# A change to a kernel

A Trainium2 kernel in Tile for eight cores. Each change is traced through the code before it is run; then its result is given, and at the end why.

## The inputs

From the reference program:

~~~python
D_MODEL = 1024
BATCH = 1
SEQ = 4096
DEPTH = 1
D_MIX = D_MODEL
D_POOL = D_MIX // 4
POOL_WINDOWS = (2, 4, 8, 16)
N_POOL_GROUPS = len(POOL_WINDOWS)
POOL_GROUP = D_POOL // N_POOL_GROUPS
D_RWKV = D_MIX - D_POOL
HEAD_SIZE = 64
N_RWKV_HEADS = D_RWKV // HEAD_SIZE
D_DECAY_LORA = 64
D_AAA_LORA = 64
D_GATE_LORA = 128
D_RWKV_IN = 3 * D_RWKV + D_DECAY_LORA + D_AAA_LORA + D_GATE_LORA
D_IN = D_POOL + D_RWKV_IN
N_GROUPS = 4
EXPERTS_PER_GROUP = 8
N_EXPERTS = N_GROUPS * EXPERTS_PER_GROUP
TOP_K = 2
D_EXPERT = D_MODEL // 4
ROW_BLOCK = 128
LN_EPS = 1e-5
LNX_EPS = 64e-5
DEEPNORM_ALPHA = (2.0 * DEPTH) ** 0.25
DEEPNORM_BETA = (8.0 * DEPTH) ** -0.25
kernel_name = "hybrid_pool_rwkv7_hiermoe_deepnorm"
~~~

The reference program's inputs, by name, type and shape, before any split over the cores:

~~~text
x: bfloat16 [1, 4096, 1024]
w_in: bfloat16 [1, 1024, 2816]
pool_w: bfloat16 [1, 4, 64, 64]
pool_scale: bfloat16 [1, 256]
mu_shift: bfloat16 [1, 2560]
w0: bfloat16 [1, 768]
w_up: bfloat16 [1, 64, 768]
a0: bfloat16 [1, 768]
a_up: bfloat16 [1, 64, 768]
g_up: bfloat16 [1, 128, 768]
k_k: bfloat16 [1, 768]
k_a: bfloat16 [1, 768]
r_k: bfloat16 [1, 12, 64]
lnx_g: bfloat16 [1, 768]
lnx_b: bfloat16 [1, 768]
w_out: bfloat16 [1, 1024, 1024]
ln1_g: bfloat16 [1, 1024]
ln1_b: bfloat16 [1, 1024]
router_group: bfloat16 [1, 1024, 4]
router_group_b: bfloat16 [1, 4]
router_expert: bfloat16 [1, 1024, 32]
router_expert_b: bfloat16 [1, 32]
exp_gate: bfloat16 [1, 32, 1024, 256]
exp_up: bfloat16 [1, 32, 1024, 256]
exp_down: bfloat16 [1, 32, 256, 1024]
ln2_g: bfloat16 [1, 1024]
ln2_b: bfloat16 [1, 1024]
~~~

## The kernel

This version passes the check below. Parts that the changes do not touch are left out, as marked.

~~~python
import math
from concourse import mybir
import concourse.bass as bass
from concourse.bass import IndirectOffsetOnAxis
from concourse.kernels.custom_comms.mesh import tile_mesh_allgather_device, tile_mesh_alltoall_device
from concourse.replica_groups import get_cc_xor_peer_info
F32 = mybir.dt.float32
BF = mybir.dt.bfloat16
I32 = mybir.dt.int32
U32 = mybir.dt.uint32
ALU = mybir.AluOpType
ACT = mybir.ActivationFunctionType
RG = [list(range(8))]
NOSYNC = mybir.DependencyInfo(mybir.DependencyClass.NoSync, mybir.DependencyReason.DATA)
T = 512
NT = 4
HALO = 16
TH = T + HALO
NP = 6
C = 64
NCH = T // C
ALPHA = 2.0 ** 0.25
GD = math.exp(-0.5)
CAP = 208
NB = 13
GS = 2
NBF = 36
LN_EPS = 1e-5
LNX_EPS = 64e-5
BIG = 100000.0
def input_shard_spec():
    return {}
def kernel(tc, ins, outs):
    nc = tc.nc
    V, S, G, PE, SY = nc.vector, nc.scalar, nc.gpsimd, nc.tensor, nc.sync
    x, out = ins["x"], outs[0]
    pid = nc.partition_id()
    snd = nc.dram_tensor("snd", [8 * CAP, 1024], BF)
    rcv = nc.dram_tensor("rcv", [8 * CAP, 1024], BF)
    ret = nc.dram_tensor("ret", [8 * CAP, 1024], BF)
    back = nc.dram_tensor("back", [8 * CAP, 1024], BF)
    def mm(o, l, r, start=True, stop=True):
        PE.matmul(o, lhsT=l, rhs=r, start=start, stop=stop)
    def act(o, i, f, bias=None, scale=None):
        kw = {}
        if bias is not None:
            kw["bias"] = bias
        if scale is not None:
            kw["scale"] = scale
        S.activation(o, i, f, **kw)
    def tt(o, a, b, op, eng=None):
        (eng or V).tensor_tensor(o, a, b, op=op)
    ctx_pools = []
    def pool(name, bufs=1, **kw):
        p = tc.tile_pool(name=name, bufs=bufs, **kw)
        ctx_pools.append(p)
        return p.__enter__()
    cst = pool("cst")
    big = pool("bigp", bufs=1)
    ps = pool("ps", bufs=2, space=bass.MemoryType.PSUM)
    wtp = pool("wtp")
    n_keep = len(ctx_pools)
    BANKS = {"one": 4, "pe": 2, "sc": 2}
    turn = ["one", "sc", "one", "pe", "one", "sc", "one", "pe"]
    def bank(tag):
        return ps.tile([128, 512], F32, tag=tag, bufs=BANKS[tag], name="p1")
    def p1():
        turn.append(turn.pop(0))
        return bank(turn[-1])
    pi = cst.tile([128, 1], I32, name="pi")
    G.iota(pi[:], pattern=[[0, 1]], base=0, channel_multiplier=1)
    pf = cst.tile([128, 1], F32, name="pf")
    V.tensor_copy(pf[:], pi[:])
    ident = cst.tile([128, 128], BF, name="ident")
    G.memset(ident[:], 0.0)
    G.affine_select(ident[:], ident[:], pattern=[[-1, 128]], compare_op=ALU.not_equal, fill=1.0, base=0, channel_multiplier=1)
    idp = cst.tile([128, 64], BF, name="idp")
    V.tensor_copy(idp[0:64, :], ident[0:64, 0:64])
    V.tensor_copy(idp[64:128, :], ident[64:128, 64:128])
    cmat = cst.tile([128, 64], BF, name="cmat")
    V.tensor_scalar(cmat[:], idp[:], -1.0 / 64.0, None, op0=ALU.add)
    bones = cst.tile([128, 128], BF, name="bones")
# ... lines 83 to 85 left out
    bones64 = cst.tile([128, 128], BF, name="bones64")
    V.tensor_scalar(bones64[:], bones[:], 1.0 / 64.0, None, op0=ALU.mult)
    ones = cst.tile([128, 128], BF, name="ones")
    V.memset(ones[:], 1.0)
    ti = cst.tile([128, 64], I32, name="ti")
    G.iota(ti[0:64, :], pattern=[[0, 64]], base=0, channel_multiplier=1)
    G.iota(ti[64:128, :], pattern=[[0, 64]], base=0, channel_multiplier=1)
    si = cst.tile([128, 64], I32, name="si")
    G.iota(si[:], pattern=[[1, 64]], base=0, channel_multiplier=0)
    xo_i = cst.tile([128, 64], I32, name="xo_i")
    tt(xo_i[:], ti[:], si[:], ALU.bitwise_xor)
    xo = cst.tile([128, 64], F32, name="xo")
    V.tensor_copy(xo[:], xo_i[:])
    tf = cst.tile([128, 64], F32, name="tf")
    V.tensor_copy(tf[:], ti[:])
    sf = cst.tile([128, 64], F32, name="sf")
    V.tensor_copy(sf[:], si[:])
    m_up = cst.tile([128, 64], BF, name="m_up")
    tt(m_up[:], tf[:], sf[:], ALU.is_lt)
    m_upi = cst.tile([128, 64], BF, name="m_upi")
    tt(m_upi[:], tf[:], sf[:], ALU.is_le)
    m_lo = cst.tile([128, 64], F32, name="m_lo")
    tt(m_lo[:], tf[:], sf[:], ALU.is_gt)
    m_upn = cst.tile([128, 64], BF, name="m_upn")
    V.tensor_scalar(m_upn[:], m_up[:], -1.0, None, op0=ALU.mult)
    m_upin = cst.tile([128, 64], BF, name="m_upin")
    V.tensor_scalar(m_upin[:], m_upi[:], -1.0, None, op0=ALU.mult)
    idn = cst.tile([128, 64], BF, name="idn")
    V.tensor_scalar(idn[:], idp[:], -1.0, None, op0=ALU.mult)
    lvh = {}
    t1s = [cst.tile([128, 64], F32, name=f"lt{i}") for i in range(2)]
    for b in (1, 2, 4, 8, 16, 32):
        m = cst.tile([128, 256], BF, name=f"lv{b}")
        t1 = t1s[b in (1, 4, 16)]
# ... lines 120 to 126 left out
        th = cst.tile([128, 32], BF, name=f"th{b}")
# ... lines 128 to 130 left out
    m1Th = cst.tile([128, 256], BF, name="m1Th")
# ... lines 132 to 134 left out
    smask = cst.tile([128, T], F32, name="smask")
    V.memset(smask[:], 1.0)
    V.memset(smask[:].rearrange("p (c t) -> p c t", t=C)[:, :, 0:1], 0.0)
    tri = cst.tile([128, 128], BF, name="tri")
    G.memset(tri[:], 1.0)
    G.affine_select(tri[:], tri[:], pattern=[[1, 128]], compare_op=ALU.is_gt, fill=0.0, base=0, channel_multiplier=-1)
    flg8 = cst.tile([128, 8], F32, name="flg8")
    V.memset(flg8[:], 1.0)
    V.memset(flg8[:, 0:1], 0.0)
    flag = cst.tile([128, 1], F32, name="flag")
    V.tensor_copy(flag[:], flg8[:, bass.ds(pid, 1)])
    i8_i = cst.tile([128, 8], I32, name="i8_i")
    G.iota(i8_i[:], pattern=[[1, 8]], base=0, channel_multiplier=0)
    i8 = cst.tile([128, 8], F32, name="i8")
    V.tensor_copy(i8[:], i8_i[:])
    i8m = cst.tile([128, 8], F32, name="i8m")
    V.tensor_scalar(i8m[:], i8[:], -16.0, None, op0=ALU.add)
    on8 = cst.tile([128, 8], F32, name="on8")
    V.memset(on8[:], 1.0)
    vb_i = cst.tile([128, NBF], I32, name="vb_i")
    G.iota(vb_i[:], pattern=[[128, NBF]], base=0, channel_multiplier=1)
    vb = cst.tile([128, NBF], F32, name="vb")
    V.tensor_copy(vb[:], vb_i[:])
    alf = cst.tile([128, 128], F32, name="alf")
    V.tensor_scalar(alf[:], ident[:], ALPHA, None, op0=ALU.mult)
    alh = cst.tile([128, 128], BF, name="alh")
    V.tensor_copy(alh[:], alf[:])
    all_ = cst.tile([128, 128], BF, name="all_")
    tt(all_[:], alf[:], alh[:], ALU.subtract)
    def bc(m, n=NCH):
        return m[:].unsqueeze(1).to_broadcast([128, n, 64])
    up = pool("up", bufs=3)
    wpool = pool("wpool")
    fp = pool("fp", bufs=1)
    xtok_ = [up.tile([128, 2, 1024], BF, name="xtok", tag="Xs", bufs=2) for _ in range(2)]
    for i in range(2):
        SY.dma_start(out=xtok_[i][:], in_=x[0, bass.ds(pid * T + i * 256, 256), :].rearrange("(a p) n -> p a n", p=128))
    xh = up.tile([HALO, 1024], BF, name="xh", tag="W2", bufs=4)
    SY.dma_start(out=xh[:], in_=x[0, bass.ds((pid * T + (4096 - HALO)) % 4096, HALO), :])
    pblk = cst.tile([64, 128], BF, name="pblk")
# ... lines 175 to 180 left out
        S.dma_start(out=pblk[r0:r0 + n, :], in_=src.rearrange("(a b) -> a b", b=128))
# ... lines 182 to 184 left out
    NCHK = 2816 // 256
    wt = [None] * NCHK
    order = [10, 1, 4, 7, 2, 5, 8, 3, 6, 9, 0]
    lw = cst.tile([128, 768], BF, name="lw")
    gup = cst.tile([128, 768], BF, name="gup")
    for n_, j in enumerate(order):
        wt[j] = wtp.tile([128, 8, 256], BF, name="wt", tag="wt", bufs=4)
# ... lines 192 to 196 left out
    def wcol(ft):
        j, o = ft // 2, (ft % 2) * 128
        return lambda k: wt[j][:, k, o:o + 128]
    pwb = cst.tile([128, 2, 128], BF, name="pwb")
# ... lines 201 to 203 left out
        S.dma_start(out=pwb[h0:h0 + 64, g // 2, h0:h0 + 64], in_=ins["pool_w"][0, g])
# ... lines 205 to 207 left out
    prm = cst.tile([128, 64], F32, name="prm")
    V.tensor_copy(prm[:], ptb[:, 0:64])
    omu = cst.tile([128, 20], F32, name="omu")
    V.tensor_scalar(omu[:], prm[:, 0:20], -1.0, 1.0, op0=ALU.mult, op1=ALU.add)
    omka = cst.tile([128, 6], F32, name="omka")
    V.tensor_scalar(omka[:], prm[:, prow["k_a"]:prow["k_a"] + 6], -1.0, 1.0, op0=ALU.mult, op1=ALU.add)
    def par(nm, i):
        return prm[:, prow[nm] + i:prow[nm] + i + 1]
    bonesR = cst.tile([128, NP, 128], BF, name="bonesR")
    for i in range(NP):
        V.tensor_scalar(bonesR[:, i, :], bones[:], par("r_k", i), None, op0=ALU.mult)
    cbias = cst.tile([128, 4], F32, name="cbias")
# ... lines 220 to 223 left out
    xT = wpool.tile([128, 8, TH], BF, name="xT")
# ... lines 225 to 238 left out
    zp = pool("zp", bufs=3)
    def project(ft, pk=None):
        w = wcol(ft)
        pz = [(pk or p1)(), (pk or p1)()]
        for hf in range(2):
            for k in range(8):
                mm(pz[hf][:, 0:264], w(k), xT[:, k, hf * 264:(hf + 1) * 264], start=(k == 0), stop=(k == 7))
        return pz
    def shifted(ft, dst, pk=None):
        pz = project(ft, pk)
        r = ft - 2
        zs = zp.tile([128, TH + 2], BF, name="zs")
        V.memset(zs[:, 0:1], 0.0)
        for hf in range(2):
            o = hf * 264
            act(zs[:, 1 + o:265 + o], pz[hf][:, 0:264], ACT.Copy, scale=prm[:, r:r + 1])
            V.scalar_tensor_tensor(dst[:, o:o + 264], pz[hf][:, 0:264], omu[:, r:r + 1], zs[:, o:o + 264], op0=ALU.mult, op1=ALU.add)
    poolT = big.tile([128, 2, T], BF, name="poolT")
    lz = zp.tile([128, TH], BF, name="lz", tag="lz", bufs=1)
    shifted(20, lz[:])
    lact = wpool.tile([128, T], BF, name="lact")
    sigs = [S.activation(lact[0:64, :], lz[0:64, HALO:], ACT.Tanh)]
    V.tensor_copy(lact[64:128, :], lz[64:128, HALO:])
    gz = zp.tile([128, TH], BF, name="gz", tag="lz", bufs=1)
    shifted(21, gz[:])
    gact = wpool.tile([128, T], BF, name="gact")
    sigs.append(S.activation(gact[:], gz[:, HALO:], ACT.Sigmoid))
    sigw, siga = [], []
    for p_ in range(NP):
# ... lines 268 to 270 left out
        sw = wpool.tile([128, T], BF, name=f"sw{p_}")
# ... lines 272 to 275 left out
        a_ = wpool.tile([128, T], BF, name=f"sa{p_}")
# ... lines 277 to 280 left out
    for i in sigs:
        tc.add_manual_dep(pre.ins, i.ins.name, NOSYNC, reason="the sigmoids use the table set before")
    def exp(o, i, f, **kw):
        i_ = S.activation(o, i, f, **kw)
        tc.add_manual_dep(i_.ins, pre.ins.name, NOSYNC, reason="uses the table set that holds both Exp and Ln")
    RqP = [big.tile([128, T], BF, name=f"RqP{i}") for i in range(NP)]
    Y0 = [big.tile([128, T], BF, name=f"Y0{i}") for i in range(NP)]
    G1 = [big.tile([128, T], BF, name=f"G1{i}") for i in range(NP)]
    G2 = [big.tile([128, T], BF, name=f"G2{i}") for i in range(NP)]
    pay = big.tile([128, NP, 128], BF, name="pay")
    def c3(ap):
        return ap.rearrange("p (c t) -> p c t", t=C)
    HS = (slice(0, 64), slice(64, 128))
    def units(o, l, r, start=True, stop=True):
        for c in range(NCH):
            for hs in HS:
                mm(o(hs, c), l(hs, c), r(hs, c), start=start, stop=stop)
    def us(t, w=64):
        return lambda hs, c: t[hs, c * w:(c + 1) * w]
    def us3(t, lo=0):
        return lambda hs, c: t[hs, c, lo:lo + 64]
    def halfq(q, b, bit):
        return q[:].rearrange("p (m w s) -> p m w s", w=2, s=b)[:, :, bit, :]
    def halfv(t, b, bit):
        return t[:].rearrange("p c (n w s) -> p (c n) w s", w=2, s=b)[:, :, bit, :]
    def cmp3(ap, b):
        return ap[:, 0:256].rearrange("p (m s) -> p m s", s=b)
    def c3x(q):
        return q[:].rearrange("p (c t) -> p c t", t=128)
    class St:
        pass
    def ew(p_, pew):
        s = St()
        def ftile(nm, dt=BF, n=T, bufs=1):
            return fp.tile([128, n], dt, name=nm, tag=nm, bufs=bufs)
# ... lines 316 to 326 left out
        cum = ftile("cum", F32)
        V.tensor_tensor_scan(cum[:], smask[:], sw[:], 0.0, op0=ALU.mult, op1=ALU.add)
        wb = fp.tile([128, NCH, C + 1], BF, name="wb", tag="wb")
# ... lines 330 to 335 left out
        kk = ftile("kk")
# ... lines 337 to 342 left out
        lnf = ftile("lnf", F32)
# ... lines 344 to 380 left out
    def utile(nm, w=64, bufs=2):
        return up.tile([128, NCH, w], BF, name=nm, tag=nm, bufs=bufs)
    def chain(s, p_, g):
        pp = p_ % GS
        def gram(l, r, mask, nm, pool_mask=False, bufs=2):
            q = bank("one")
            units(us(q), us(l), us(r))
            o = utile(nm, bufs=bufs)
            if pool_mask:
                act(o[:], c3(q[:]), ACT.Copy)
                tt(o[:], o[:], bc(mask), ALU.mult, G)
            else:
                tt(o[:], c3(q[:]), bc(mask), ALU.mult)
            return o
        NT_ = gram(s.Bn, s.Kt, m_upn, "NT_")
        q = bank("one")
        units(us(q), us(s.Kt), us(s.Bn))
        N1 = up.tile([128, 256], BF, name="N1", tag="N1", bufs=2)
# ... lines 399 to 404 left out
        P1 = up.tile([128, 256], BF, name="P1", tag="P1", bufs=2)
# ... lines 406 to 409 left out
        RH = utile("RH", 128)
        Vc, Bt, ktk = utile("Vc", bufs=4), utile("Bt", bufs=4), utile("ktk", bufs=4)
        def tokmajor(src, rhs, dst3):
            q = bank("one")
            units(us(q), us(src), lambda hs, c: rhs[hs, :])
            act(dst3, c3(q[:]), ACT.Copy)
        akT = rbT = rkT = None
        for li, b in enumerate((2, 4, 8, 16, 32)):
            X = Xz[b][pp]
# ... lines 419 to 444 left out
            elif li == 3:
                q = bank("one")
                units(us(q), us3(akT), us3(Vc))
                act(RH[:, :, 64:128], c3(q[:]), ACT.Copy)
            yield
        W2 = utile("W2", 128, 4)
        for hf in range(2):
            q = bank("one")
            qv = c3x(q)
            for c in range(4):
                for hs in HS:
                    mm(qv[hs, c, :], Pm[hs, hf * 4 + c, :], RH[hs, hf * 4 + c, :])
            act(W2[:, hf * 4:hf * 4 + 4, :], qv, ACT.Copy)
        yield
        q = bank("one")
        for c in range(NCH):
            for hs in HS:
                o = q[hs, c * 64:(c + 1) * 64]
                mm(o, idp[hs, :], idp[hs, :], start=True, stop=False)
                mm(o, W2[hs, c, 0:64], Bt[hs, c, :], start=False, stop=True)
        GT = utile("GT", bufs=4)
        act(GT[:], c3(q[:]), ACT.Copy)
        yield
        q = bank("one")
        for c in range(NCH):
            for hs in HS:
                o = q[hs, c * 64:(c + 1) * 64]
                mm(o, idp[hs, :], s.Rt[hs, c * 64:(c + 1) * 64], start=True, stop=False)
                mm(o, W2[hs, c, 0:64], rbT[hs, c, :], start=False, stop=True)
        Rq = up.tile([128, T], BF, name="Rq", tag="Rq", bufs=4)
        act(Rq[:], q[:], ACT.Copy)
        s.W2, s.GT, s.Bt, s.ktk, s.Vc, s.Rq, s.rbT, s.rkT = W2, GT, Bt, ktk, Vc, Rq, rbT, rkT
        yield
    def state_chain(ss, g):
        Xs = up.tile([128, NCH + 1, GS, 128], BF, name="Xs", tag="Xs", bufs=2)
        G.tensor_copy(Xs[:, 0, :, 0:64], bc(idp, GS))
        G.memset(Xs[:, 0, :, 64:128], 0.0)
        for c in range(NCH):
            q = bank("sc")
            qv = q[:, 0:GS * 128].rearrange("p (a n) -> p a n", n=128)
            for pp in range(GS):
                s = ss[pp]
                for hs in HS:
                    mm(qv[hs, pp, 64:128], s.Bt[hs, c, :], s.W2[hs, c, 64:128], start=True, stop=False)
                    mm(qv[hs, pp, 64:128], s.ktk[hs, c, :], s.Vc[hs, c, :], start=False, stop=False)
                    mm(qv[hs, pp, 64:128], s.GT[hs, c, :], Xs[hs, c, pp, 64:128], start=False, stop=True)
                    mm(qv[hs, pp, 0:64], s.GT[hs, c, :], Xs[hs, c, pp, 0:64])
            tt(Xs[:, c + 1, :, :], qv, dCg[g][:, :, c:c + 1].to_broadcast([128, GS, 128]), ALU.mult)
            yield
        for pp in range(GS):
            s = ss[pp]
            p_ = g * GS + pp
            q = bank("sc")
            units(us(q), lambda hs, c: Xs[hs, c, pp, 0:64], us(s.Rq))
            act(RqP[p_][:], q[:], ACT.Copy)
            yield
            q = bank("sc")
            for c in range(NCH):
                for hs in HS:
                    o = q[hs, c * 64:(c + 1) * 64]
                    mm(o, s.W2[hs, c, 64:128], s.rbT[hs, c, :], start=True, stop=False)
                    mm(o, s.Vc[hs, c, :], s.rkT[hs, c, :], start=False, stop=False)
                    mm(o, Xs[hs, c, pp, 64:128], s.Rq[hs, c * 64:(c + 1) * 64], start=False, stop=True)
            act(Y0[p_][:], q[:], ACT.Copy)
            yield
        q = bank("sc")
        for pp in range(GS):
            for hs in HS:
                mm(q[hs, pp * 64:(pp + 1) * 64], Xs[hs, NCH, pp, 0:64], idp[hs, :])
        act(pay[:, g * GS:g * GS + GS, 0:64], q[:, 0:GS * 64].rearrange("p (a n) -> p a n", n=64), ACT.Copy)
        G.tensor_copy(pay[:, g * GS:g * GS + GS, 64:128], Xs[:, NCH, :, 64:128])
    NEB = 4
    NG = NP // GS
    dCg = [fp.tile([128, GS, NCH], F32, name=f"dCg{g}") for g in range(NG)]
    Xz = {}
    for b in (2, 4, 8, 16, 32):
        Xz[b] = [up.tile([128, NCH, 64], BF, name=f"X{b}_{i}", bufs=1) for i in range(GS)]
        for i in range(GS):
            G.tensor_copy(Xz[b][i][:], bc(idp))
    def lockstep(gens):
        out_ = [None] * len(gens)
        live = list(range(len(gens)))
        while live:
            for i in list(live):
                try:
                    v = next(gens[i])
                    out_[i] = v if v is not None else out_[i]
                except StopIteration:
                    live.remove(i)
        return out_
    zt = wpool.tile([128, 1024], BF, name="zt")
    G.memset(zt[:], 0.0)
    def ew_group(g, res):
        for i in range(GS):
            for v in ew(g * GS + i, p1 if g == 0 else (lambda: bank("pe"))):
                yield
            res.append(v)
    def chain_group(g, ss):
        gens = [chain(ss[i], g * GS + i, g) for i in range(GS)]
        while gens:
            for q_ in list(gens):
                if next(q_, 1) == 1:
                    gens.remove(q_)
            yield
    def trace(*streams):
        live = [[g_, n, 0.0] for g_, n in streams]
        while live:
            for st in list(live):
                st[2] += st[1]
                while st[2] >= 1:
                    st[2] -= 1
                    if next(st[0], 1) == 1:
                        live.remove(st)
                        break
    def zero_fill():
        V.tensor_scalar(zt[:, 0:1], RqP[1][:, 0:1], 0.0, None, op0=ALU.mult)
        for buf in (snd, ret):
            bv = buf[:].rearrange("(r p) n -> p r n", p=128)
            SY.dma_start(out=bv, in_=zt[:].unsqueeze(1).to_broadcast([128, 8 * CAP // 128, 1024]))
        yield
    s0, s1, s2 = [], [], []
    trace((ew_group(0, s0), 1))
    trace((chain_group(0, s0), 1), (ew_group(1, s1), 1.3))
    trace((state_chain(s0, 0), 1), (chain_group(1, s1), 1), (ew_group(2, s2), 1.3))
    trace((state_chain(s1, 1), 1), (chain_group(2, s2), 1), (zero_fill(), 1))
    trace((state_chain(s2, 2), 1))
    winv = cst.tile([128, 2, 16], F32, name="winv")
    wfull = cst.tile([128, 2], F32, name="wfull")
    for g in range(4):
        V.memset(wfull[(g % 2) * 64:(g % 2) * 64 + 64, g // 2:g // 2 + 1], 1.0 / (2 << g))
    cnt_i = cst.tile([128, 16], I32, name="cnt_i")
    G.iota(cnt_i[:], pattern=[[1, 16]], base=1, channel_multiplier=0)
    cntf = cst.tile([128, 16], F32, name="cntf")
    V.tensor_copy(cntf[:], cnt_i[:])
    cinv = cst.tile([128, 16], F32, name="cinv")
    V.reciprocal(cinv[:], cntf[:])
    dinv = cst.tile([128, 16], F32, name="dinv")
    omf = cst.tile([128, 1], F32, name="omf")
    V.tensor_scalar(omf[:], flag[:], -1.0, 1.0, op0=ALU.mult, op1=ALU.add)
    for j in range(2):
        V.tensor_scalar(dinv[:], cinv[:], wfull[:, j:j + 1], wfull[:, j:j + 1], op0=ALU.max, op1=ALU.subtract)
        V.tensor_scalar(winv[:, j, :], dinv[:], omf[:], wfull[:, j:j + 1], op0=ALU.mult, op1=ALU.add)
    for j in range(2):
        pz = project(j)
        z0 = fp.tile([128, TH], F32, name="pz0", tag="cum")
        for hf in range(2):
            act(z0[:, hf * 264:(hf + 1) * 264], pz[hf][:, 0:264], ACT.Copy)
        s2 = fp.tile([128, TH], F32, name="ps2", tag="ps2")
        tt(s2[:, 1:], z0[:, 1:], z0[:, :TH - 1], ALU.add, G)
        dm = fp.tile([128, T], F32, name="dm", tag="lnf")
        hA, hB = slice(0, 64), slice(64, 128)
        s4 = fp.tile([128, TH], F32, name="ps4", tag="ps4")
        if j == 0:
            tt(s4[hB, 3:], s2[hB, 3:], s2[hB, 1:TH - 2], ALU.add, G)
            G.tensor_copy(s4[hA, HALO:], s2[hA, HALO:])
            fin_sum = s4
        else:
            tt(s4[:, 3:], s2[:, 3:], s2[:, 1:TH - 2], ALU.add, G)
            s8 = zp.tile([128, TH], F32, name="ps8", bufs=1)
            tt(s8[:, 7:], s4[:, 7:], s4[:, 3:TH - 4], ALU.add, G)
            fin_sum = s2
            tt(s2[hB, 15:], s8[hB, 15:], s8[hB, 7:TH - 8], ALU.add, G)
            G.tensor_copy(s2[hA, HALO:], s8[hA, HALO:])
        V.tensor_scalar(dm[:], fin_sum[:, HALO:], wfull[:, j:j + 1], None, op0=ALU.mult)
        tt(dm[:, 0:16], fin_sum[:, HALO:2 * HALO], winv[:, j, :], ALU.mult)
        db = fp.tile([128, T], BF, name="db", tag="kk")
        tt(db[:], dm[:], z0[:, HALO:], ALU.subtract)
        q = p1()
        mm(q[:], pwb[:, j, :], db[:])
        act(poolT[:, j, :], q[:], ACT.Copy, scale=par("pool_scale", j))
    for pl in reversed(ctx_pools[n_keep:]):
        pl.__exit__(None, None, None)
    del ctx_pools[n_keep:]
    wp2 = pool("wp2", reuse_waits="tile")
    wE = pool("wE", reuse_waits="tile")
    wpo = pool("wpo", reuse_waits="tile")
    fq = pool("fq", bufs=1, reuse_waits="tile")
    rt = wp2.tile([128, 8, 36], BF, name="rt")
    rbias = wp2.tile([128, 36], BF, name="rbias")
    lng = wp2.tile([128, 4, 1024], BF, name="lng")
    h = wp2.tile([128, NT, 1024], BF, name="h")
    wg = wE.tile([128, 4, 8, 512], BF, name="wg")
    wd = wE.tile([128, 4, 2, 1024], BF, name="wd")
    wo_ = []
    for j in range(4):
        w_ = wtp.tile([128, 8, 256], BF, name="wt", tag="wt", bufs=4)
        wv = w_[:].rearrange("p k n -> p (k n)").rearrange("p (k n) -> p k n", n=1024)
        SY.dma_start(out=wv, in_=ins["w_out"][0].rearrange("(k p) n -> p k n", p=128)[:, 2 * j:2 * j + 2, :])
        wo_.append(wv)
    xt2 = wpo.tile([128, NT, 1024], BF, name="xt2")
    rwT = wpo.tile([128, 6, T], BF, name="rwT")
    mixT = [poolT[:, 0, :], poolT[:, 1, :]] + [rwT[:, i, :] for i in range(6)]
    gath = fq.tile([128, 8, NP * 128], BF, name="gath")
    tile_mesh_allgather_device(tc, gath[:], pay[:].rearrange("p a n -> p (a n)"), "R p f -> S p R f", replica_groups=RG)
    g4 = gath[:].rearrange("p r (a n) -> p r a n", n=128)
    G.tensor_copy(xt2[:, :, 0:1], gath[:, 0:4, 0:1])
    G.tensor_copy(lng[:, :, 0:1], gath[:, 0:4, 0:1])
    G.tensor_copy(wg[:, :, 0, 0:512:256], gath[:, 0:4, 0:2])
    G.tensor_copy(wd[:, :, 0, 0:1], gath[:, 0:4, 0:1])
    G.tensor_copy(rt[:, 0, 0:8:4], gath[:, 0, 0:2])
    SY.dma_start(out=xt2[:], in_=x[0, bass.ds(pid * T, T), :].rearrange("(a p) n -> p a n", p=128))
    S.dma_start(out=rt[:, :, 0:4], in_=ins["router_group"][0].rearrange("(k p) n -> p k n", p=128))
    S.dma_start(out=rt[:, :, 4:36], in_=ins["router_expert"][0].rearrange("(k p) n -> p k n", p=128))
    S.dma_start(out=rbias[:, 0:4], in_=ins["router_group_b"][0].partition_broadcast(128))
    S.dma_start(out=rbias[:, 4:36], in_=ins["router_expert_b"][0].partition_broadcast(128))
    for i, nm in enumerate(("ln1_g", "ln1_b", "ln2_g", "ln2_b")):
        S.dma_start(out=lng[:, i, :], in_=ins[nm][0].partition_broadcast(128))
    for xx in range(4):
        e = pid + 8 * xx
        SY.dma_start(out=wg[:, xx, :, 0:256], in_=ins["exp_gate"][0, bass.ds(e, 1)].rearrange("o (k p) n -> p (o k) n", p=128))
        SY.dma_start(out=wg[:, xx, :, 256:512], in_=ins["exp_up"][0, bass.ds(e, 1)].rearrange("o (k p) n -> p (o k) n", p=128))
        SY.dma_start(out=wd[:, xx, :, :], in_=ins["exp_down"][0, bass.ds(e, 1)].rearrange("o (k p) n -> p (o k) n", p=128))
    Sall = fq.tile([128, 8, NP * 64], BF, name="Sall")
    V.memset(Sall[:, 0, :], 0.0)
    V.tensor_copy(Sall[:, 1, :].rearrange("p (a n) -> p a n", n=64), g4[:, 0, :, 64:128])
    for q_ in range(1, 7):
        q = p1()
        for p_ in range(NP):
            for hs in HS:
                mm(q[hs, p_ * 64:(p_ + 1) * 64], g4[hs, q_, p_, 0:64], Sall[hs, q_, p_ * 64:(p_ + 1) * 64])
        tt(Sall[:, q_ + 1, :].rearrange("p (a n) -> p a n", n=64), q[:, 0:384].rearrange("p (a n) -> p a n", n=64),
           g4[:, q_, :, 64:128], ALU.add)
    Sin = fq.tile([128, NP * 64], BF, name="Sin")
    V.tensor_copy(Sin[:], Sall[:, bass.ds(pid, 1), :].rearrange("p o n -> p (o n)"))
    for p_ in range(NP):
        q = p1()
        for hs in HS:
            mm(q[hs, :], Sin[hs, p_ * 64:(p_ + 1) * 64], RqP[p_][hs, :])
        yc = fq.tile([128, T], BF, bufs=3, name="yc", tag="yc")
        tt(yc[:], q[:], Y0[p_][:], ALU.add)
        sq = fq.tile([128, T], BF, bufs=3, name="sq", tag="sq")
        act(sq[:], yc[:], ACT.Square)
        pv = p1()
        mm(pv[:], bones64[:], sq[:])
        rs = fq.tile([128, T], BF, bufs=3, name="rs", tag="rs")
        lv = fq.tile([128, T], F32, bufs=3, name="lv", tag="lv")
        exp(lv[:], pv[:], ACT.Ln, bias=cbias[:, 1:2])
        exp(rs[:], lv[:], ACT.Exp, scale=-0.5)
        t1 = fq.tile([128, T], BF, bufs=3, name="t1", tag="t1")
        tt(t1[:], yc[:], G1[p_][:], ALU.mult)
        tt(t1[:], t1[:], rs[:], ALU.mult)
        tt(mixT[2 + p_], t1[:], G2[p_][:], ALU.add)
    def layernorm(src, dst, gi):
        st = lp.tile([128, 2, 6], F32, name="st")
        for i in range(2):
            V.bn_stats(st[:, i, :], src[i][:])
        mv = lp.tile([128, 2], F32, name="mv")
        V.bn_aggr(mv[:], st[:])
        rs = lp.tile([128, 2], F32, name="rsd")
        exp(rs[:, 0:1], mv[:, 1:2], ACT.Ln, bias=cbias[:, 2:3])
        exp(rs[:, 0:1], rs[:, 0:1], ACT.Exp, scale=-0.5)
        V.scalar_tensor_tensor(rs[:, 1:2], mv[:, 0:1], -1.0, rs[:, 0:1], op0=ALU.mult, op1=ALU.mult)
        t0 = lp.tile([128, 1024], BF, name="lt0")
        for i in range(2):
            act(t0[:, i * 512:(i + 1) * 512], src[i][:], ACT.Identity, scale=rs[:, 0:1], bias=rs[:, 1:2])
        tt(t0[:], t0[:], lng[:, gi, :], ALU.mult)
        tt(dst, t0[:], lng[:, gi + 1, :], ALU.add)
    ctx_pools.pop().__exit__(None, None, None)
    lp = pool("lp", bufs=2, reuse_waits="tile")
    lg = wp2.tile([128, NT, 36], F32, name="lg")
    for a in range(NT):
        q = [p1(), p1()]
        for hf in range(2):
            for k in range(8):
                mm(q[hf][:], mixT[k][:, a * 128:(a + 1) * 128], wo_[k // 2][:, k % 2, hf * 512:(hf + 1) * 512], start=(k == 0), stop=False)
            xs = xt2[:, a, hf * 512:(hf + 1) * 512]
            mm(q[hf][:], alh[:], xs, start=False, stop=False)
            mm(q[hf][:], all_[:], xs, start=False, stop=True)
        layernorm(q, h[:, a, :], 0)
        hT = lp.tile([128, 8, 128], BF, name="hT")
        q = p1()
        qb = q[:].bitcast(BF)
        for k in range(8):
            PE.transpose(qb[:, k * 128:(k + 1) * 128], h[:, a, k * 128:(k + 1) * 128], ident[:])
        act(hT[:].rearrange("p k t -> p (k t)"), qb, ACT.Copy)
        ql = p1()
        for k in range(8):
            mm(ql[:, 0:36], hT[:, k, :], rt[:, k, :], start=(k == 0), stop=(k == 7))
        tt(lg[:, a, :], ql[:, 0:36], rbias[:], ALU.add)
    AX = mybir.AxisListType.X
    def rc(nm, shape, dt=F32):
        return wp2.tile([128] + shape, dt, name=nm)
    def first_onehot(vals, mx, n, nm):
        eq = rc(nm + "e", [NT, n])
        tt(eq[:], vals, mx.to_broadcast([128, NT, n]), ALU.is_equal)
        tt(eq[:], eq[:], i8m[:, 0:n].unsqueeze(1).to_broadcast([128, NT, n]), ALU.mult)
        mn = rc(nm + "m", [NT, 1])
        V.tensor_reduce(mn[:], eq[:], op=ALU.min, axis=AX)
        o = rc(nm + "o", [NT, n])
        tt(o[:], i8m[:, 0:n].unsqueeze(1).to_broadcast([128, NT, n]), mn[:].to_broadcast([128, NT, n]), ALU.is_equal)
        return o
    gl = lg[:, :, 0:4]
    gmx = rc("gmx", [NT, 1])
    V.tensor_reduce(gmx[:], gl, op=ALU.max, axis=AX)
    ge = rc("ge", [NT, 4])
    tt(ge[:], gl, gmx[:].to_broadcast([128, NT, 4]), ALU.subtract)
    exp(ge[:], ge[:], ACT.Exp)
    gmk = first_onehot(gl, gmx[:], 4, "g1")
    el4 = rc("el4", [NT, 4, 8])
    tt(el4[:], lg[:, :, 4:36].rearrange("p a (g e) -> p a g e", e=8), gmk[:].unsqueeze(3).to_broadcast([128, NT, 4, 8]), ALU.mult)
    es = rc("es", [NT, 8])
    tt(el4[:, :, 0:2, :], el4[:, :, 0:2, :], el4[:, :, 2:4, :], ALU.add)
# ... lines 747 to 752 left out
    V.tensor_reduce(em[:, :, 1:2], es2[:], op=ALU.max, axis=AX)
    o8.append(first_onehot(es2[:], em[:, :, 1:2], 8, "o2"))
    oh = rc("oh", [NT, 2, 32])
    for j in range(2):
        tt(oh[:, :, j, :].rearrange("p a (g e) -> p a g e", e=8), gmk[:].unsqueeze(3).to_broadcast([128, NT, 4, 8]),
           o8[j][:].unsqueeze(2).to_broadcast([128, NT, 4, 8]), ALU.mult)
    Ms = rc("Ms", [NT, 32], BF)
    tt(Ms[:], oh[:, :, 0, :], oh[:, :, 1, :], ALU.add)
    gs = rc("gs", [NT, 1])
    V.reduce_sum(gs[:], ge[:], axis=AX)
    ex = rc("ex", [NT, 1])
    tt(ex[:], em[:, :, 1:2], em[:, :, 0:1], ALU.subtract)
    exp(ex[:], ex[:], ACT.Exp)
    den = rc("den", [NT, 1])
    V.scalar_tensor_tensor(den[:], ex[:], 1.0, gs[:], op0=ALU.add, op1=ALU.mult)
    wgt = rc("wgt", [NT, 2])
    V.reciprocal(wgt[:, :, 0:1], den[:])
    tt(wgt[:, :, 1:2], wgt[:, :, 0:1], ex[:], ALU.mult)
    q = p1()
    qp = q[:].rearrange("p (a e) -> p a e", e=32)
    for a in range(NT):
# ... lines 774 to 778 left out
    def scatter(done, buf, rows, src, n):
        i = G.indirect_dma_start(out=buf[:], out_offset=IndirectOffsetOnAxis(ap=rows, axis=0),
                                 in_=src, in_offset=None, bounds_check=n - 1, oob_is_err=False)
        for d in done:
            tc.declare_no_dep(i.ins, d.ins, reason="the scatters write disjoint rows")
        done.append(i)
    cnt = rc("cnt", [32])
    V.tensor_copy(cnt[:], qp[:, 4, :])
    call = rc("call", [8, 32])
    tile_mesh_allgather_device(tc, call[:], cnt[:], "R p f -> S p R f", replica_groups=RG)
    xoff = rc("xoff", [4, 8])
    V.memset(xoff[:, 0, :], 0.0)
# ... lines 791 to 793 left out
    dst = rc("dst", [NT, 32])
    tt(dst[:], qp[:, 0:4, :], xoff[:].rearrange("p x c -> p (x c)").unsqueeze(1).to_broadcast([128, NT, 32]), ALU.add)
    pos = rc("pos", [NT, 2])
    dcr = rc("dcr", [NT, 2])
    jk = rc("jk", [NT, 2, 32])
    tt(jk[:], oh[:], dst[:].unsqueeze(2).to_broadcast([128, NT, 2, 32]), ALU.mult)
    V.reduce_sum(pos[:], jk[:], axis=AX)
    jk8 = rc("jk8", [NT, 2, 8])
    for j in range(2):
        tt(jk8[:, :, j, :], o8[j][:], i8[:].unsqueeze(1).to_broadcast([128, NT, 8]), ALU.mult)
    V.reduce_sum(dcr[:], jk8[:], axis=AX)
    idxf = rc("idxf", [NT, 2])
# ... lines 806 to 812 left out
    for a in range(NT):
        for j in range(2):
            scatter(sent, snd, idx[:, a, j:j + 1], h[:, a, :], 8 * CAP)
    tile_mesh_alltoall_device(tc, rcv[:].flatten(), snd[:].flatten(), "R (S c) -> S (R c)", replica_groups=RG)
    def receiver(cap, nb, pre):
        cs8 = rc(pre + "cs8", [8])
        V.tensor_scalar(cs8[:], i8[:], float(cap), None, op0=ALU.mult)
        fidx = rc(pre + "fidx", [4, 9])
        V.memset(fidx[:], BIG)
        tt(fidx[:, :, 0:8], rxo[:], cs8[:].unsqueeze(1).to_broadcast([128, 4, 8]), ALU.add)
        tt(fidx[:, :, 0:8], fidx[:, :, 0:8], vst[:, :, 0:8], ALU.subtract)
        ff = fidx[:].rearrange("p x s -> p (x s)")
# ... lines 825 to 828 left out
        big3 = lp.tile([128, nb, 36], F32, name=pre + "big3", bufs=1)
# ... lines 830 to 855 left out
    vst = rc("vst", [4, 9])
    tt(vst[:], cst_[:], pst[:, 0:4].unsqueeze(2).to_broadcast([128, 4, 9]), ALU.add)
    rixi = receiver(CAP, NB, "f")
    xb = rc("xb", [NBF])
# ... lines 860 to 882 left out
    V.tensor_copy(fli[:], fl[:, 0:1])
    ep = pool("ep", bufs=2, reuse_waits="tile")
    xgs = [ep.tile([128, 1024], BF, name=f"xg{i}", bufs=1) for i in range(4)]
    for t_ in xgs:
        G.memset(t_[:].bitcast(F32), 0.0)
    def block_up(xg, xv):
        q = p1()
        qb = q[:].bitcast(BF)
        for k in range(8):
            PE.transpose(qb[:, k * 128:(k + 1) * 128], xg[:, k * 128:(k + 1) * 128], ident[:])
        xgT = ep.tile([128, 8, 128], BF, name="xgT", bufs=3)
        V.tensor_copy(xgT[:].rearrange("p k t -> p (k t)"), qb)
        q = p1()
        for k in range(8):
            mm(q[:], xgT[:, k, :], wg[:, bass.ds(xv, 1), k, :].rearrange("p o n -> p (o n)"), start=(k == 0), stop=(k == 7))
        sl = ep.tile([128, 256], BF, name="sl")
        act(sl[:], q[:, 0:256], ACT.Silu)
        hd = ep.tile([128, 256], BF, name="hd")
        tt(hd[:], q[:, 256:512], sl[:], ALU.mult)
        return hd
    def block_down(hd, xv, yo):
        q = p1()
        qb = q[:].bitcast(BF)
        for k in range(2):
            PE.transpose(qb[:, k * 128:(k + 1) * 128], hd[:, k * 128:(k + 1) * 128], ident[:])
        hdT = ep.tile([128, 256], BF, name="hdT")
        V.tensor_copy(hdT[:], qb[:, 0:256])
        for hf in range(2):
            q = p1()
            for k in range(2):
                mm(q[:], hdT[:, k * 128:(k + 1) * 128],
                   wd[:, bass.ds(xv, 1), k, hf * 512:(hf + 1) * 512].rearrange("p o n -> p (o n)"), start=(k == 0), stop=(k == 1))
            if hf == 0:
                act(yo[:, 0:512], q[:], ACT.Copy)
            else:
                V.tensor_copy(yo[:, 512:1024], q[:])
    def expert_blocks(nb, src, dest, rows, n, done):
        late = None
        for b in range(nb + 1):
# ... lines 922 to 928 left out
            if late is not None:
                hd, xv_, b_ = late
                yo = ep.tile([128, 1024], BF, name="yo", bufs=4)
# ... lines 932 to 934 left out
    expert_blocks(NB, rcv, ret, rixi, 8 * CAP, [])
    tile_mesh_alltoall_device(tc, back[:].flatten(), ret[:].flatten(), "R (S c) -> S (R c)", replica_groups=RG)
    yj = wp2.tile([128, NT, 2, 1024], BF, name="yj")
    G.memset(yj[:].rearrange("p a j n -> p (a j n)").bitcast(F32), 0.0)
# ... lines 939 to 943 left out
    with tc.If(flv > 0):
        full = [nc.dram_tensor(nm, [8 * T, 1024], BF) for nm in ("snd_f", "rcv_f", "ret_f", "back_f")]
# ... lines 946 to 953 left out
        for a in range(NT):
            for j in range(2):
                G.indirect_dma_start(out=sndf[:], out_offset=IndirectOffsetOnAxis(ap=idx2[:, a, j:j + 1], axis=0),
                                     in_=h[:, a, :], in_offset=None, bounds_check=8 * T - 1, oob_is_err=False)
        tile_mesh_alltoall_device(tc, rcvf[:].flatten(), sndf[:].flatten(), "R (S c) -> S (R c)", replica_groups=RG)
        rix2 = receiver(T, NBF, "s")
        expert_blocks(NBF, rcvf, retf, rix2, 8 * T, [])
        tile_mesh_alltoall_device(tc, backf[:].flatten(), retf[:].flatten(), "R (S c) -> S (R c)", replica_groups=RG)
        for a in range(NT):
            for j in range(2):
                G.indirect_dma_start(out=yj[:, a, j, :], out_offset=None, in_=backf[:],
                                     in_offset=IndirectOffsetOnAxis(ap=idx2[:, a, j:j + 1], axis=0), bounds_check=8 * T - 1, oob_is_err=False)
    for _ in range(4):
        ctx_pools.pop().__exit__(None, None, None)
    lp = pool("lp2", bufs=2, reuse_waits="tile")
    finp = pool("finp", reuse_waits="tile")
    fin = finp.tile([128, 7, NT, 1024], BF, name="fin")
    for r in range(7):
        (G if r % 2 else V).memset(fin[:, r].rearrange("p a n -> p (a n)").bitcast(F32), 0.0)
    with tc.collective(replica_groups=RG, shared_outs=[fin[:]], sems=NT) as cc:
        for a in range(NT):
            q = [p1(), p1()]
            for j in range(2):
                dg = lp.tile([128, 128], BF, name=f"dg{j}")
                V.tensor_scalar(dg[:], ident[:], wgt[:, a, j:j + 1], None, op0=ALU.mult)
                for hf in range(2):
                    mm(q[hf][:], dg[:], yj[:, a, j, hf * 512:(hf + 1) * 512], start=(j == 0), stop=False)
            for hf in range(2):
                mm(q[hf][:], alh[:], h[:, a, hf * 512:(hf + 1) * 512], start=False, stop=False)
                mm(q[hf][:], all_[:], h[:, a, hf * 512:(hf + 1) * 512], start=False, stop=True)
            layernorm(q, h[:, a, :], 2)
            for arm in tc.SwitchCoreId([mybir.EngineType.Pool], n=128):
                rank = arm.logical % 8
                if rank == 0:
# ... lines 988 to 992 left out
                    cc.wait_inc(cc.sems[a], inc, acquire=[fin[:, :, a, :]])
                else:
                    pi_ = get_cc_xor_peer_info(arm.logical, rank)
                    cc.remote_dma(fin[:, rank - 1, a, :], h[:, a, :], remote_sem=cc.sems[a], pid=pi_.peer_pid,
                                  routing_id=pi_.peer_routing_id, dma_engine_mask=pi_.peer_dma_mask)
            SY.dma_start(out=out[0, a * 128:(a + 1) * 128, :], in_=h[:, a, :])
            ov = out[0, 512:4096, :].rearrange("(r a p) n -> p r a n", p=128, a=NT)
            SY.dma_start(out=ov[:, :, a, :], in_=fin[:, :, a, :])
    for pl in reversed(ctx_pools):
        pl.__exit__(None, None, None)
~~~

## The check

Each version is built for the chip and then run in the instruction-level simulator with its race detector on. The run must end, and the outputs must be finite and agree with the reference within bounds. A version can fail by a data race, a semaphore race, a deadlock, NaN or inf, wrong values, a read of memory that it has not written, or a refusal by the build. The simulator fills memory that was never written with NaN and refuses most reads of bytes that still belong to an earlier tile. Tile gives a tile its slot at its first write; tiles of one tag take their slots in the order in which the code first writes them, while other ready work may be reordered; a deadlock over slots is found when the kernel is built.

## Change 1, to the kernel above

~~~diff
--- before.py
+++ after.py
@@ -562,12 +562,6 @@
             bv = buf[:].rearrange("(r p) n -> p r n", p=128)
             SY.dma_start(out=bv, in_=zt[:].unsqueeze(1).to_broadcast([128, 8 * CAP // 128, 1024]))
         yield
-    s0, s1, s2 = [], [], []
-    trace((ew_group(0, s0), 1))
-    trace((chain_group(0, s0), 1), (ew_group(1, s1), 1.3))
-    trace((state_chain(s0, 0), 1), (chain_group(1, s1), 1), (ew_group(2, s2), 1.3))
-    trace((state_chain(s1, 1), 1), (chain_group(2, s2), 1), (zero_fill(), 1))
-    trace((state_chain(s2, 2), 1))
     winv = cst.tile([128, 2, 16], F32, name="winv")
     wfull = cst.tile([128, 2], F32, name="wfull")
     for g in range(4):
@@ -584,45 +578,103 @@
     for j in range(2):
         V.tensor_scalar(dinv[:], cinv[:], wfull[:, j:j + 1], wfull[:, j:j + 1], op0=ALU.max, op1=ALU.subtract)
         V.tensor_scalar(winv[:, j, :], dinv[:], omf[:], wfull[:, j:j + 1], op0=ALU.mult, op1=ALU.add)
-    for j in range(2):
-        pz = project(j)
-        z0 = fp.tile([128, TH], F32, name="pz0", tag="cum")
-        for hf in range(2):
-            act(z0[:, hf * 264:(hf + 1) * 264], pz[hf][:, 0:264], ACT.Copy)
-        s2 = fp.tile([128, TH], F32, name="ps2", tag="ps2")
-        tt(s2[:, 1:], z0[:, 1:], z0[:, :TH - 1], ALU.add, G)
-        dm = fp.tile([128, T], F32, name="dm", tag="lnf")
-        hA, hB = slice(0, 64), slice(64, 128)
-        s4 = fp.tile([128, TH], F32, name="ps4", tag="ps4")
-        if j == 0:
-            tt(s4[hB, 3:], s2[hB, 3:], s2[hB, 1:TH - 2], ALU.add, G)
-            G.tensor_copy(s4[hA, HALO:], s2[hA, HALO:])
-            fin_sum = s4
-        else:
-            tt(s4[:, 3:], s2[:, 3:], s2[:, 1:TH - 2], ALU.add, G)
-            s8 = zp.tile([128, TH], F32, name="ps8", bufs=1)
-            tt(s8[:, 7:], s4[:, 7:], s4[:, 3:TH - 4], ALU.add, G)
-            fin_sum = s2
-            tt(s2[hB, 15:], s8[hB, 15:], s8[hB, 7:TH - 8], ALU.add, G)
-            G.tensor_copy(s2[hA, HALO:], s8[hA, HALO:])
-        V.tensor_scalar(dm[:], fin_sum[:, HALO:], wfull[:, j:j + 1], None, op0=ALU.mult)
-        tt(dm[:, 0:16], fin_sum[:, HALO:2 * HALO], winv[:, j, :], ALU.mult)
-        db = fp.tile([128, T], BF, name="db", tag="kk")
-        tt(db[:], dm[:], z0[:, HALO:], ALU.subtract)
-        q = p1()
-        mm(q[:], pwb[:, j, :], db[:])
-        act(poolT[:, j, :], q[:], ACT.Copy, scale=par("pool_scale", j))
+    def pooling():
+        for j in range(2):
+            pz = project(j, lambda: bank("pe"))
+            yield
+            z0 = fp.tile([128, TH], F32, name="pz0", tag="cum")
+            for hf in range(2):
+                act(z0[:, hf * 264:(hf + 1) * 264], pz[hf][:, 0:264], ACT.Copy)
+            s2 = fp.tile([128, TH], F32, name="ps2", tag="ps2")
+            tt(s2[:, 1:], z0[:, 1:], z0[:, :TH - 1], ALU.add, G)
+            yield
+            dm = fp.tile([128, T], F32, name="dm", tag="lnf")
+            hA, hB = slice(0, 64), slice(64, 128)
+            s4 = fp.tile([128, TH], F32, name="ps4", tag="ps4")
+            if j == 0:
+                tt(s4[hB, 3:], s2[hB, 3:], s2[hB, 1:TH - 2], ALU.add, G)
+                G.tensor_copy(s4[hA, HALO:], s2[hA, HALO:])
+                fin_sum = s4
+            else:
+                tt(s4[:, 3:], s2[:, 3:], s2[:, 1:TH - 2], ALU.add, G)
+                s8 = zp.tile([128, TH], F32, name="ps8", bufs=1)
+                tt(s8[:, 7:], s4[:, 7:], s4[:, 3:TH - 4], ALU.add, G)
+                fin_sum = s2
+                tt(s2[hB, 15:], s8[hB, 15:], s8[hB, 7:TH - 8], ALU.add, G)
+                G.tensor_copy(s2[hA, HALO:], s8[hA, HALO:])
+            V.tensor_scalar(dm[:], fin_sum[:, HALO:], wfull[:, j:j + 1], None, op0=ALU.mult)
+            tt(dm[:, 0:16], fin_sum[:, HALO:2 * HALO], winv[:, j, :], ALU.mult)
+            db = fp.tile([128, T], BF, name="db", tag="kk")
+            tt(db[:], dm[:], z0[:, HALO:], ALU.subtract)
+            q = bank("pe")
+            mm(q[:], pwb[:, j, :], db[:])
+            act(poolT[:, j, :], q[:], ACT.Copy, scale=par("pool_scale", j))
+            yield
+    s0, s1, s2 = [], [], []
+    trace((ew_group(0, s0), 1))
+    trace((chain_group(0, s0), 1), (ew_group(1, s1), 1.3))
+    trace((state_chain(s0, 0), 1), (chain_group(1, s1), 1), (ew_group(2, s2), 1.3))
+    trace((state_chain(s1, 1), 1), (chain_group(2, s2), 1), (zero_fill(), 1), (pooling(), 0.5))
+    for _ in range(2):
+        ctx_pools.pop().__exit__(None, None, None)
+    gp = pool("gp", reuse_waits="tile")
+    def exchange(g):
+        gath = gp.tile([128, 8, GS * 128], BF, name=f"gath{g}")
+        tile_mesh_allgather_device(tc, gath[:], pay[:, g * GS:(g + 1) * GS, :].rearrange("p a n -> p (a n)"), "R p f -> S p R f", replica_groups=RG)
+        gaths.append(gath)
+        yield
+        g4 = gath[:].rearrange("p r (a n) -> p r a n", n=128)
+        Sall = gp.tile([128, 8, GS * 64], BF, name=f"Sall{g}")
+        V.memset(Sall[:, 0, :], 0.0)
+        V.tensor_copy(Sall[:, 1, :].rearrange("p (a n) -> p a n", n=64), g4[:, 0, :, 64:128])
+        for q_ in range(1, 7):
+            q = bank("pe")
+            for pp in range(GS):
+                for hs in HS:
+                    mm(q[hs, pp * 64:(pp + 1) * 64], g4[hs, q_, pp, 0:64], Sall[hs, q_, pp * 64:(pp + 1) * 64])
+            tt(Sall[:, q_ + 1, :].rearrange("p (a n) -> p a n", n=64), q[:, 0:GS * 64].rearrange("p (a n) -> p a n", n=64),
+               g4[:, q_, :, 64:128], ALU.add)
+            yield
+        Sin = gp.tile([128, GS * 64], BF, name=f"Sin{g}")
+        V.tensor_copy(Sin[:], Sall[:, bass.ds(pid, 1), :].rearrange("p o n -> p (o n)"))
+        for pp in range(GS):
+            p_ = g * GS + pp
+            q = bank("one")
+            for hs in HS:
+                mm(q[hs, :], Sin[hs, pp * 64:(pp + 1) * 64], RqP[p_][hs, :])
+            yc = gp.tile([128, T], BF, bufs=3, name="yc", tag="yc")
+            tt(yc[:], q[:], Y0[p_][:], ALU.add)
+            sq = gp.tile([128, T], BF, bufs=2, name="sq", tag="sq")
+            act(sq[:], yc[:], ACT.Square)
+            pv = bank("one")
+            mm(pv[:], bones64[:], sq[:])
+            lv = gp.tile([128, T], F32, bufs=2, name="lv", tag="lv")
+            exp(lv[:], pv[:], ACT.Ln, bias=cbias[:, 1:2])
+            rs = gp.tile([128, T], BF, bufs=2, name="rs", tag="rs")
+            exp(rs[:], lv[:], ACT.Exp, scale=-0.5)
+            t1 = gp.tile([128, T], BF, bufs=2, name="t1", tag="t1")
+            tt(t1[:], yc[:], G1[p_][:], ALU.mult)
+            tt(t1[:], t1[:], rs[:], ALU.mult)
+            tt(RqP[p_][:], t1[:], G2[p_][:], ALU.add)
+            yield
+    gaths = []
+    def exchanges(*gs_):
+        for g in gs_:
+            yield from exchange(g)
+    trace((state_chain(s2, 2), 1), (exchanges(0, 1), 1.5))
+    trace((exchanges(2), 1))
+    gate = cst.tile([128, 8], BF, name="gate")
+    G.tensor_copy(gate[:], gaths[-1][:, :, 0])
     for pl in reversed(ctx_pools[n_keep:]):
         pl.__exit__(None, None, None)
     del ctx_pools[n_keep:]
     wp2 = pool("wp2", reuse_waits="tile")
-    wE = pool("wE", reuse_waits="tile")
-    wpo = pool("wpo", reuse_waits="tile")
-    fq = pool("fq", bufs=1, reuse_waits="tile")
+    xt2 = wp2.tile([128, NT, 1024], BF, name="xt2")
     rt = wp2.tile([128, 8, 36], BF, name="rt")
     rbias = wp2.tile([128, 36], BF, name="rbias")
     lng = wp2.tile([128, 4, 1024], BF, name="lng")
     h = wp2.tile([128, NT, 1024], BF, name="h")
+    wE = pool("wE", reuse_waits="tile")
     wg = wE.tile([128, 4, 8, 512], BF, name="wg")
     wd = wE.tile([128, 4, 2, 1024], BF, name="wd")
     wo_ = []
@@ -631,17 +683,12 @@
         wv = w_[:].rearrange("p k n -> p (k n)").rearrange("p (k n) -> p k n", n=1024)
         SY.dma_start(out=wv, in_=ins["w_out"][0].rearrange("(k p) n -> p k n", p=128)[:, 2 * j:2 * j + 2, :])
         wo_.append(wv)
-    xt2 = wpo.tile([128, NT, 1024], BF, name="xt2")
-    rwT = wpo.tile([128, 6, T], BF, name="rwT")
-    mixT = [poolT[:, 0, :], poolT[:, 1, :]] + [rwT[:, i, :] for i in range(6)]
-    gath = fq.tile([128, 8, NP * 128], BF, name="gath")
-    tile_mesh_allgather_device(tc, gath[:], pay[:].rearrange("p a n -> p (a n)"), "R p f -> S p R f", replica_groups=RG)
-    g4 = gath[:].rearrange("p r (a n) -> p r a n", n=128)
-    G.tensor_copy(xt2[:, :, 0:1], gath[:, 0:4, 0:1])
-    G.tensor_copy(lng[:, :, 0:1], gath[:, 0:4, 0:1])
-    G.tensor_copy(wg[:, :, 0, 0:512:256], gath[:, 0:4, 0:2])
-    G.tensor_copy(wd[:, :, 0, 0:1], gath[:, 0:4, 0:1])
-    G.tensor_copy(rt[:, 0, 0:8:4], gath[:, 0, 0:2])
+    mixT = [poolT[:, 0, :], poolT[:, 1, :]] + [RqP[i][:] for i in range(6)]
+    G.tensor_copy(xt2[:, :, 0:1], gate[:, 0:4].unsqueeze(2))
+    G.tensor_copy(lng[:, :, 0:1], gate[:, 0:4].unsqueeze(2))
+    G.tensor_copy(wg[:, :, 0, 0:512:256], gate[:].rearrange("p (a b) -> p a b", b=2))
+    G.tensor_copy(wd[:, :, 0, 0:1], gate[:, 0:4].unsqueeze(2))
+    G.tensor_copy(rt[:, 0, 0:8:4], gate[:, 0:2])
     SY.dma_start(out=xt2[:], in_=x[0, bass.ds(pid * T, T), :].rearrange("(a p) n -> p a n", p=128))
     S.dma_start(out=rt[:, :, 0:4], in_=ins["router_group"][0].rearrange("(k p) n -> p k n", p=128))
     S.dma_start(out=rt[:, :, 4:36], in_=ins["router_expert"][0].rearrange("(k p) n -> p k n", p=128))
@@ -654,36 +701,6 @@
         SY.dma_start(out=wg[:, xx, :, 0:256], in_=ins["exp_gate"][0, bass.ds(e, 1)].rearrange("o (k p) n -> p (o k) n", p=128))
         SY.dma_start(out=wg[:, xx, :, 256:512], in_=ins["exp_up"][0, bass.ds(e, 1)].rearrange("o (k p) n -> p (o k) n", p=128))
         SY.dma_start(out=wd[:, xx, :, :], in_=ins["exp_down"][0, bass.ds(e, 1)].rearrange("o (k p) n -> p (o k) n", p=128))
-    Sall = fq.tile([128, 8, NP * 64], BF, name="Sall")
-    V.memset(Sall[:, 0, :], 0.0)
-    V.tensor_copy(Sall[:, 1, :].rearrange("p (a n) -> p a n", n=64), g4[:, 0, :, 64:128])
-    for q_ in range(1, 7):
-        q = p1()
-        for p_ in range(NP):
-            for hs in HS:
-                mm(q[hs, p_ * 64:(p_ + 1) * 64], g4[hs, q_, p_, 0:64], Sall[hs, q_, p_ * 64:(p_ + 1) * 64])
-        tt(Sall[:, q_ + 1, :].rearrange("p (a n) -> p a n", n=64), q[:, 0:384].rearrange("p (a n) -> p a n", n=64),
-           g4[:, q_, :, 64:128], ALU.add)
-    Sin = fq.tile([128, NP * 64], BF, name="Sin")
-    V.tensor_copy(Sin[:], Sall[:, bass.ds(pid, 1), :].rearrange("p o n -> p (o n)"))
-    for p_ in range(NP):
-        q = p1()
-        for hs in HS:
-            mm(q[hs, :], Sin[hs, p_ * 64:(p_ + 1) * 64], RqP[p_][hs, :])
-        yc = fq.tile([128, T], BF, bufs=3, name="yc", tag="yc")
-        tt(yc[:], q[:], Y0[p_][:], ALU.add)
-        sq = fq.tile([128, T], BF, bufs=3, name="sq", tag="sq")
-        act(sq[:], yc[:], ACT.Square)
-        pv = p1()
-        mm(pv[:], bones64[:], sq[:])
-        rs = fq.tile([128, T], BF, bufs=3, name="rs", tag="rs")
-        lv = fq.tile([128, T], F32, bufs=3, name="lv", tag="lv")
-        exp(lv[:], pv[:], ACT.Ln, bias=cbias[:, 1:2])
-        exp(rs[:], lv[:], ACT.Exp, scale=-0.5)
-        t1 = fq.tile([128, T], BF, bufs=3, name="t1", tag="t1")
-        tt(t1[:], yc[:], G1[p_][:], ALU.mult)
-        tt(t1[:], t1[:], rs[:], ALU.mult)
-        tt(mixT[2 + p_], t1[:], G2[p_][:], ALU.add)
     def layernorm(src, dst, gi):
         st = lp.tile([128, 2, 6], F32, name="st")
         for i in range(2):
@@ -699,7 +716,6 @@
             act(t0[:, i * 512:(i + 1) * 512], src[i][:], ACT.Identity, scale=rs[:, 0:1], bias=rs[:, 1:2])
         tt(t0[:], t0[:], lng[:, gi, :], ALU.mult)
         tt(dst, t0[:], lng[:, gi + 1, :], ALU.add)
-    ctx_pools.pop().__exit__(None, None, None)
     lp = pool("lp", bufs=2, reuse_waits="tile")
     lg = wp2.tile([128, NT, 36], F32, name="lg")
     for a in range(NT):
@@ -963,7 +979,7 @@
             for j in range(2):
                 G.indirect_dma_start(out=yj[:, a, j, :], out_offset=None, in_=backf[:],
                                      in_offset=IndirectOffsetOnAxis(ap=idx2[:, a, j:j + 1], axis=0), bounds_check=8 * T - 1, oob_is_err=False)
-    for _ in range(4):
+    for _ in range(3):
         ctx_pools.pop().__exit__(None, None, None)
     lp = pool("lp2", bufs=2, reuse_waits="tile")
     finp = pool("finp", reuse_waits="tile")
~~~

### Trace

1. Hunks in order.
- Hunk 1 removes the five `trace` lines before the window tables.
- Hunk 2 turns the pool branch into generator `pooling()` (tags cum, ps2, lnf, ps4, kk and ps8; banks "pe"), puts the traces back, and adds pooling to the fourth. It pops two pools and opens `gp` with `reuse_waits="tile"`. `exchange(g)` does one allgather, one prefix product and one group norm per pair, and writes `RqP[p_]` in place. `gate` in cst replaces the gather as the source of the gating copies. xt2 moves to wp2; wpo and fq go.
- Hunks 4 and 5 remove the old prefix product and the pop of fq.
- Hunk 6 changes four pops to three.

2. Pooling, moved before `state_chain(s2, 2)`. Does anything read a name that does not exist yet? `winv`, `wfull` and `dinv` are written before the traces. The inner `s2` is local to the generator, so the list `s2` given to the chains survives. `project(j, ...)` takes two "pe" banks of two, and `q = bank("pe")` is a third. Its slot frees when both `act` reads into z0 finish, and those precede it. For j=1 the two project banks follow the j=0 copies in the same way. At that point ew_group(2) has finished tracing, so cum, lnf and kk get their next tiles after ew's. `trace` runs every stream to its end, so poolT is complete. Closed.

3. Which pools are popped? The opening order is cst, bigp, ps, wtp, up, wpool, fp, zp. `for _ in range(2): ctx_pools.pop()` closes zp, then fp. After that line the code still runs `trace((state_chain(s2, 2), 1), (exchanges(0, 1), 1.5))`. What does state_chain(s2, 2) read?
- Xs is `up.tile`; up stays open.
- W2, GT, Bt, ktk, Vc and Rq are `utile` or `up.tile`. rbT and rkT come from lines left out in chain; `gram` makes its results with `utile`.
- RqP, Y0 and pay are in bigp; idp is in cst.
- `dCg[g][:, :, c:c + 1]` is a multiplier in each step, and `dCg = [fp.tile([128, GS, NCH], F32, name=f"dCg{g}") for g in range(NG)]`. That is fp.

4. So dCg[2] is read after its pool has closed. First trip, c=0: `tt(Xs[:, 1, :, :], qv, dCg[2][:, :, 0:1]...)`. Generator bodies do not run until `next`, so none of the eight reads is traced before the pops. Middle trip c=4 and last trip c=7 do the same. In the old version fp stayed open until after the last state chain, so these reads were covered.

5. Does anything take those bytes? gp is opened directly after the pop and starts where the freed space starts. Per partition: three gaths of 8*256*2 = 4096 are 12288; three Salls of 2048 are 6144; three Sins of 256 are 768; yc 3072, sq 2048, lv 4096, rs 2048, t1 2048. That is 32512 bytes. The printed fp tags include cum, wb, kk, lnf, ps2 and ps4, and dCg is 2*8*4 = 64 bytes for each g. dCg's offset inside fp cannot be formed, as ew is partly left out, but gp reaches 32.5 KB into the freed range.

6. When is the first gp tile written? The fifth trace advances state_chain once (Xs initialisation and c=0), then exchanges by 1.5. So exchange(0) traces the allgather into gath0 when only the c=0 read is on the page, and the reads for c=1 to 7 come after it. Round two steps exchange twice more: Sall0 memset, copy and first products. By c=7 the Sall0 rows, Sin0, yc and the rest are also being written. None of these writes depends on the later dCg[2] reads through data.

7. Could the release of dCg[2] be held back by its late readers? If each release waits for all accessors, gath0 would wait for the c=7 multiply, and state_chain reads nothing that exchange(0) writes, so no cycle is visible: state_chain uses "sc" banks, exchange uses "pe" and "one". That would make the version survive. However, the pool exit ends fp's tiles in the code's order, before these reads, and gp is allotted over them. Whether the builder lets late readers of a closed pool keep the bytes is not printed. The straightforward reading is that dCg[2] no longer owns its bytes when read.

8. The pay slices. exchange(0) reads pay[:, 0:2], written by state_chain(s0); exchange(1) reads 2:4; state_chain(s2) writes 4:6 meanwhile. Disjoint, and exchange(2) runs in a trace after that writer. Closed.

9. The prefix product. For q_=1 to 6, `mm(q[hs, 0:64 or 64:128], g4[hs, q_, pp, 0:64], Sall[hs, q_, ...])` writes 128 columns of a bank, each complete in one matmul, and `tt` has one PSUM input. Sall rows 0 and 1 are written first and row 7 last, so `Sall[:, bass.ds(pid, 1), :]` reads a written row for pid 0 to 7. Closed.

10. RqP in place: matmul reads RqP[p_], yc depends on it, and t1 on yc; then `tt(RqP[p_][:], t1[:], G2[p_][:], ALU.add)`. zero_fill's read of RqP[1] was traced earlier. Data dependence orders the write after the reads.

11. gate: `gaths[-1][:, :, 0]` is [128, 8], copied before gp closes. The gating copies have shapes [128,4,1], [128,4,2] and [128,2], SBUF to SBUF on GpSimd, legal as the Trainium skill only bars that engine from PSUM. Closed.

12. The pops at the end: the list is cst, bigp, ps, wtp, wp2, wE, lp, ep; three pops remove ep, lp and wE, and keep wp2 with h, yj and wgt. Right. xt2 adds 8192 bytes to wp2, but wpo's 8192 + 6144 and fq are gone; fin needs 57344 after wE's 49152 and ep's and lp's tiles are freed. No space fault is visible.

13. Weighing. One fault stands: dCg[2] is read by state_chain(s2, 2) in all eight steps after fp was closed and gp laid over its space. The likely first symptom is a refused read of bytes that now belong to another tile. An objection raised by the builder, or a hold on the release that saves it, is the remaining doubt. Everything else closes. The forecast is a failing read of another tile's data.

Verdict before the run: it reads memory that it has not written, or goes out of bounds (chance of passing: 22 in 100).

### Result

The version passed the check.

## Why change 1 passed

A near version deadlocked:

~~~text
concourse.bass_interp.DeadlockException: Deadlock detected!
Tile p1_5923 (needed by I-5934, InstMatmult from kernel.py::43) is waiting for a slot of tag 'sc' of pool 'ps' (bufs=2); all of that tag's slots are held by p1_5809, p1_5866.
If the tiles on a line above must be live at the same time, raise bufs= for their tag or give some of them another tag.
Core 0, ins I-5754, BassTilePoolBoundary (release boundary of pool gp) from kernel.py::667 deadlocked waiting for instruction I-5781, InstTensorCopy from kernel.py::689 to complete in instruction I-5754
[cut]
~~~

From that version to this one:

~~~diff
--- before.py
+++ after.py
@@ -664,4 +664,6 @@
     trace((state_chain(s2, 2), 1), (exchanges(0, 1), 1.5))
     trace((exchanges(2), 1))
+    gate = cst.tile([128, 8], BF, name="gate")
+    G.tensor_copy(gate[:], gaths[-1][:, :, 0])
     for pl in reversed(ctx_pools[n_keep:]):
         pl.__exit__(None, None, None)
@@ -683,10 +685,9 @@
         wo_.append(wv)
     mixT = [poolT[:, 0, :], poolT[:, 1, :]] + [RqP[i][:] for i in range(6)]
-    gath = gaths[-1]
-    G.tensor_copy(xt2[:, :, 0:1], gath[:, 0:4, 0:1])
-    G.tensor_copy(lng[:, :, 0:1], gath[:, 0:4, 0:1])
-    G.tensor_copy(wg[:, :, 0, 0:512:256], gath[:, 0:4, 0:2])
-    G.tensor_copy(wd[:, :, 0, 0:1], gath[:, 0:4, 0:1])
-    G.tensor_copy(rt[:, 0, 0:8:4], gath[:, 0, 0:2])
+    G.tensor_copy(xt2[:, :, 0:1], gate[:, 0:4].unsqueeze(2))
+    G.tensor_copy(lng[:, :, 0:1], gate[:, 0:4].unsqueeze(2))
+    G.tensor_copy(wg[:, :, 0, 0:512:256], gate[:].rearrange("p (a b) -> p a b", b=2))
+    G.tensor_copy(wd[:, :, 0, 0:1], gate[:, 0:4].unsqueeze(2))
+    G.tensor_copy(rt[:, 0, 0:8:4], gate[:, 0:2])
     SY.dma_start(out=xt2[:], in_=x[0, bass.ds(pid * T, T), :].rearrange("(a p) n -> p a n", p=128))
     S.dma_start(out=rt[:, :, 0:4], in_=ins["router_group"][0].rearrange("(k p) n -> p k n", p=128))
~~~

The place most likely to break is the hand-over from `gp` to the pools opened after it. The gating copies must follow the last gather, but the tiles they write belong to `wp2` and `wE`, opened once `gp` is closed.

`G.tensor_copy(gate[:], gaths[-1][:, :, 0])` stands before the exit loop and puts the values in `cst`, which stays open. The copies then read `gate`, so nothing traced after the exit touches a `gp` tile; `mixT` reads `RqP` in `bigp`.

The near version read `gath = gaths[-1]` after the exit. Its message says that the release boundary of `gp` waits for I-5781, an InstTensorCopy; counting from the hunk headers, that is the copy into `wd`. That copy likely waited for bytes the boundary frees, which closes the cycle; the cut part would name it. The 'sc' line is likely a follow-on.

The deciding rule, which the message shows, is that a pool's release waits even for accessors traced after its close. This also covers `dCg`: the release in `fp` waits for the eight multiplies of `state_chain(s2, 2)`. Those need no `gp` tile, and their "sc" banks are apart from "pe" and "one", so the wait ends. The passing run agrees.

On a chip. No chip run of this version is shown, and a pass in the simulator leaves that open.

The trace in hindsight. The forecast was wrong. Step 7 stated the right mechanism, that the release waits for all accessors and no cycle is visible, then set it aside with "the pool exit ends fp's tiles in the code's order". That was assumed without a check. The printed code then leaves one question, whether a late reader needs a tile placed over the freed space. `tt(Xs[:, c + 1, :, :], qv, dCg[g]...)` touches only `up`, "sc" and `fp`.

Step 11 checked the shapes of `gate` and said it was "copied before gp closes", but closed on legality and never asked what moving that read prevents. The old text had the gather in `fq`, open while its copies ran. The sums of step 5 recount correctly. Step 13's single fault does not exist in the passing version.

To carry over. When a Tile pool is closed before the last traced use of one of its tiles, check whether that late user writes, or depends on, a tile placed over the freed bytes.
